# A change to a kernel

A Trainium2 kernel in raw Bass. Each change is traced through the code before it is run; then its result is given, and at the end why.

## The inputs

From the reference program:

~~~python
D_MODEL = 1024
BATCH = 1
SEQ = 512
DEPTH = 1
POOL_WINDOWS = (2, 4, 8, 16)
POOL_GROUPS = len(POOL_WINDOWS)
POOL_GROUP_W = 128
POOL_W = POOL_GROUPS * POOL_GROUP_W
N_HEADS = 8
HEAD_DIM = 64
N_KV_GROUPS = 2
HEADS_PER_GROUP = N_HEADS // N_KV_GROUPS
ATTN_W = N_HEADS * HEAD_DIM
KV_W = N_KV_GROUPS * HEAD_DIM
N_KV_SLOTS = 6
N_NSA_BRANCHES = 3
CMP_BLOCK = 32
CMP_STRIDE = 16
CMP_HIDDEN = 128
SEL_BLOCK = 64
N_SELECT = 16
WINDOW = 512
QUERY_CHUNK = 16
ROPE_THETA = 500000.0
ROT_DIM = HEAD_DIM // 4
N_MERGE = 2
D_FF = 2816
CONV_WIDTH = 3
IN_W = POOL_W + ATTN_W + N_KV_SLOTS * KV_W + N_HEADS * N_NSA_BRANCHES + N_MERGE * D_MODEL
RMS_EPS = 1e-6
NEG_INF = -1e30
SEL_FORCE = 1e9
DEPTH_2 = 2
MIX_WIDTH = D_MODEL
CONV_A_WIDTH = MIX_WIDTH // 4
DIFF_WIDTH = MIX_WIDTH // 2
CONF_WIDTH = MIX_WIDTH - CONV_A_WIDTH - DIFF_WIDTH
N_DIFF_HEADS = 4
DIFF_HEAD_DIM = DIFF_WIDTH // (2 * N_DIFF_HEADS)
DIFF_V_DIM = 2 * DIFF_HEAD_DIM
SHORT_CONV_K = 3
CONF_CONV_K = 31
def setup_inputs(seed=0):
    out = dict(first_inputs(seed))
    for name, value in second_inputs(seed + 1).items():
        if name != "x":
            out[name + "_2"] = value
    return out
def setup_inputs(seed=0):
    import zlib
    import numpy as np
    out = dict(_drawn_inputs(seed))
    spreads = {}
    factors = {'q_norm_g': 8.0,
     'k_norm_g': 8.0,
     'conv_b': 7.972,
     'glu_b_2': 8.0,
     'conf_dw_b_2': 4.279,
     'conf_ln_g_2': 21.213,
     'conf_ln_b_2': 22.175,
     'lam_k1_2': 5.535,
     'lam_k2_2': 8.0,
     'diff_subln_g_2': 5.237,
     'ffn_norm_g_2': 3.651,
     'final_norm_g_2': 7.992}
    for name, (base, spread) in spreads.items():
        noise = np.random.default_rng([zlib.crc32(name.encode()), seed]).standard_normal(out[name].shape)
        drawn = base * np.exp(spread * noise) if base else spread * noise
        out[name] = jnp.asarray(drawn.astype(out[name].dtype))
    for name, factor in factors.items():
        out[name] = (out[name] * factor).astype(out[name].dtype)
    return out
~~~

## The kernel

This version passes the check below. Parts that the changes do not touch are left out, as marked.

~~~python
from contextlib import ExitStack
import numpy as np
import concourse.bass as bass
from concourse import mybir
ALU = mybir.AluOpType
ACT = mybir.ActivationFunctionType
AX = mybir.AxisListType
F32 = mybir.dt.float32
F32R = mybir.dt.float32r
BF16 = mybir.dt.bfloat16
I32 = mybir.dt.int32
P = 128
S = 512
NT = S // P
D = 1024
KD = D // P
FF = 2816
KF = FF // P
CB = 8
DOWN_CHUNKS = -(-KF // CB)
N_CMP = (S - 32) // 16 + 1
LAYERS = 2
EPS = 1e-6
# ... lines 24 to 40 left out
C = {}
# ... lines 42 to 44 left out
    C[_name] = _at
    _at += _n
NC = _at
T_IN, N_IN = 15, 15
T_MIX, N_MIX = 3 * KD, 4 * KD
T_OUT = KD
T_UP = 2 * KF
# ... lines 52 to 55 left out
T_LAYER = T_LIN + T_OUT + T_UP + T_DOWN
N_LAYER = T_LIN + T_OUT + T_UP + KD
T_ALL = T_BLOCK1 + LAYERS * T_LAYER
assert T_LAYER % 2 == 0 and N_LAYER % 2 == 0
U_BLOCK1, U_LAYER = 9, 8
NU = 16
class Count:
    def __init__(self, const, terms=()):
        self.const, self.terms = const, tuple(terms)
    def __add__(self, n):
        return Count(self.const + n, self.terms)
    def loop(self, reg, step):
        return Count(self.const, self.terms + ((reg, step),))
    def half(self):
        assert all(s % 2 == 0 for _, s in self.terms)
        return Count(self.const // 2, [(r, s // 2) for r, s in self.terms])
    def even(self):
        assert all(s % 2 == 0 for _, s in self.terms)
        return self.const % 2
    def value(self, times=1):
        v = self.const * times
        for r, s in self.terms:
            v = r * (s * times) + v
        return v
    def low(self):
        return self.const
def wait(eng, sem, count, times=1):
    if count.low() > 0:
        eng.wait_ge(sem, count.value(times))
def build(nc, x, positions, positions2, weights, par1, par2, consts, masks, w1, w2, pool_w, out):
    ctx = ExitStack()
    with ctx:
# ... lines 88 to 96 left out
        def sem(name):
            return ctx.enter_context(nc.semaphore(name))
        xs = sb("xs", [P, KD, S])
# ... lines 100 to 102 left out
        wh = sb("wh", [P, 2, CB * P], F32R)
        wl = sb("wl", [P, 2, CB * P], F32R)
        cst = sb("cst", [P, NC])
        msk = sb("msk", [P, 2 * P + 256], BF16)
        pr1 = sb("pr1", [P, NP1])
        pr2 = sb("pr2", [P, LAYERS * NP2])
        par = sb("par", [P, NP2])
        cos = sb("cos", [P, S])
        sin = sb("sin", [P, S])
        cos2 = sb("cos2", [P, S])
        sin2 = sb("sin2", [P, S])
# ... lines 114 to 119 left out
        def big(name, unit, shape, dt=F32):
            size = int(np.prod(shape[1:])) * 4
            assert unit * UNIT + size <= 44 * UNIT, name
            return at(name, shape, dt, BIG + unit * UNIT)
# ... lines 124 to 129 left out
        pairs = sb("pairs", [P, S])
        assert top[0] <= nc.sbuf_usable_end, (top[0], nc.sbuf_usable_end)
        ident = cst[:, C["ident"]:C["ident"] + P]
        rot1 = cst[:, C["rot1"]:C["rot1"] + P]
# ... lines 134 to 136 left out
        halves = cst[:, C["halves"]:C["halves"] + 2]
# ... lines 138 to 140 left out
        def c1(name, i=0):
            return pr1[:, P1[name] + i:P1[name] + i + 1]
# ... lines 143 to 162 left out
        kcf = small2[:, 224:256]
        vcf = small2[:, 256:288]
        kct = small2[:, 288:320]
        csq = small2[:, 320:352]
        cyn = small2[:, 352:384]
        ctm = small2[:, 384:416]
        hid = small2[:, 416:480].rearrange("p (g n) -> p g n", g=2)
        kvraw = big("kvraw", 0, [P, 2, S])
        kk = big("kk", 2, [P, 2, S])
        vt = big("vt", 4, [P, 2, NT, P])
        qall = big("qall", 6, [P, 4, S])
        qcur = big("qcur", 10, [P, S])
        cmp_p = big("cmp_p", 11, [P, 8, 32])
# ... lines 176 to 183 stand in the diff
        pol = big("pol", 32, [P, 4, S], F32R)
        nh = big("nh", 36, [P, 4, S], F32R)
# ... lines 186 to 188 left out
        hh = big("hh", 0, [P, KF, S], F32R)
        hl = big("hl", KF, [P, KF, S], F32R)
# ... lines 191 to 199 left out
        lvc = big("lvc", 23, [P, NT, P])
        lp = big("lp", 24, [P, 2, 2, S])
        lpt = big("lpt", 28, [P, NT, S])
        lo_ = big("lo_", 32, [P, 4, S])
        ca = big("ca", 36, [P, 2, S])
# ... lines 205 to 229 stand in the diff
        tile_out = sem("tile_out")
        xh_ready = sem("xh_ready")
        xl_ready = sem("xl_ready")
        stat_ready = sem("stat_ready")
        root_ready = sem("root_ready")
        recip_ready = sem("recip_ready")
        bc_ready = sem("bc_ready")
        bc_read = sem("bc_read")
        sq_ready = sem("sq_ready")
        rot_in = sem("rot_in")
        rot_ready = sem("rot_ready")
        rot_read = sem("rot_read")
        tr_ready = sem("tr_ready")
        tr_read = sem("tr_read")
        sine_done = sem("sine_done")
# ... lines 245 to 254 left out
        R = ready
        block = ctx.enter_context(nc.Block())
        def cols(start, n):
            return slice(start, start + n) if isinstance(start, int) else bass.ds(start, n)
        def raw_slot(t):
            v = t.value()
            return raw[:, cols((v % 4) * (CB * P), CB * P)]
# ... lines 262 to 279 stand in the diff
                    sp.wait_ge(lo_ready, t - 3)
                sp.dma_start(raw[:, (t % 4) * CB * P:(t % 4 + 1) * CB * P], weights[source])\
# ... lines 282 to 295 stand in the diff
                    src = weights[bass.ds(chunk, 1), :, :].rearrange("o p c -> (o p) c")
# ... lines 297 to 303 stand in the diff
                sp.dma_start(out[m], ybuf[:, m % 2, :]).then_inc(stored[m % 2], 16)
            for i in range(2):
                sp.wait_ge(stored[i], 16 * (KD // 2))
        @block.gpsimd
        def _(pool):
            def rest(t):
                v = t.value()
                two = cols((v % 2) * (CB * P), CB * P)
# ... lines 312 to 315 left out
            with pool.Fori(0, T_ALL + 2) as t:
                rest(Count(0).loop(t, 1))
        @block.tensor
        def _(pe):
            mm = pe.matmul
            def tile(t, n, kh, kl, blocks=CB, blk0=0, first=True, last=True, count=True, feed=None, mid=None):
                s, b = t.even(), G[n.even()]
                if first:
# ... lines 324 to 339 stand in the diff
                if count:
                    i.then_inc(chunk_done, 1)
            def xk(t, n, feed=None, mid=None):
                tile(t, n, lambda k: xh[:, k, :], lambda k: xl[:, k, :], feed=feed, mid=mid)
            def stats(u, src, cols_, n=P, per=1, tiles=NT, start=lambda i: True):
                for i in range(tiles):
                    lists = src(i)
                    for a, s_ in enumerate(lists):
                        x_ = mm(STAT[0:n, per * i:per * (i + 1)], s_, cols_, start=a == 0, stop=a == len(lists) - 1)
                x_.then_inc(stat_ready, 1)
            def spread(u, src, n=P, tiles=NT, width=S):
                pe.wait_ge(recip_ready, (u + 1).value())
                wait(pe, bc_read, u)
# ... lines 353 to 363 stand in the diff
            pool_of = {11: 0, 12: 1, 13: 2, 14: 3}
            def head_stats(n):
                u = Count(norm_of[n])
                pe.wait_ge(sq_ready, norm_of[n])
                wait(pe, root_ready, u)
                stats(u, lambda i: [sq[:, 0, i * P:(i + 1) * P]], halves, per=2)
            def head_spread(n):
                spread(Count(norm_of[n]), lambda i: pairs[:, i * P:(i + 1) * P])
            def rotate(n):
                pe.wait_ge(rot_in, rot_of[n] + 1)
                if rot_of[n]:
                    pe.wait_ge(rot_read, rot_of[n])
                mm(ROT[:, :], rot1, tmp[:, rot_of[n] % 2, :], start=True, stop=True).then_inc(rot_ready, 1)
            def turn(n):
                pe.wait_ge(tile_out, n + 1)
                if tr_of[n]:
                    pe.wait_ge(tr_read, tr_of[n])
                for i in range(NT):
                    x_ = pe.transpose(TR[:, i * P:(i + 1) * P], ybuf[:, n % 2, i * P:(i + 1) * P], ident)
                x_.then_inc(tr_ready, 1)
            def pool_mix(g):
# ... lines 385 to 440 stand in the diff
            TB = [STAT, BC]
            pe.wait_ge(tile_out, N_IN)
            pe.wait_ge(R["pool_lo"], 4)
            with pe.Fori(0, 4) as j:
# ... lines 445 to 448 left out
                for g in range(2):
                    s = (TR, OUT)[g]
                    mm(s[:, 0:P], identb, cmp_mask[:, g * P:(g + 1) * P], start=True, stop=False)
                    for i in range(NT):
                        x_ = mm(s[:, i * 32:(i + 1) * 32], qcur[g * 64:(g + 1) * 64, i * P:(i + 1) * P],
# ... lines 454 to 501 left out
            tb, nb = Count(T_IN), Count(N_IN)
            with pe.Fori(0, KD // 2) as r:
                for m in range(2):
                    t, n = (tb + 3 * m).loop(r, 6), (nb + 4 * m).loop(r, 8)
                    xk(t, n)
                    xk(t + 1, n + 1)
                    tile(t + 2, n + 2, lambda k: poh[:, k, :], lambda k: pol[:, k, :], blocks=4, count=False)
                    tile(t + 2, n + 3, lambda k: nh[:, k, :], lambda k: nl[:, k, :], blocks=4, blk0=4)
            def out_and_ffn(tb, nb, ysrc, y_ready, u, feed):
                with pe.Fori(0, KD // 2) as r:
                    pe.wait_ge(y_ready[0], y_ready[1].value())
                    for m in range(2):
# ... lines 514 to 522 stand in the diff
                tb, nb = tb + T_UP, nb + T_UP
# ... lines 524 to 533 stand in the diff
            tb, nb = out_and_ffn(Count(T_IN + T_MIX), Count(N_IN + N_MIX), (mh, ml), (R["mix_lo"], Count(KD)),
                                 Count(8), Count(KD))
            down(tb, nb, Count(KF))
            with pe.Fori(0, LAYERS) as l:
                T = Count(T_BLOCK1).loop(l, T_LAYER)
                N = Count(N_BLOCK1).loop(l, N_LAYER)
                U0 = Count(U_BLOCK1).loop(l, U_LAYER)
                feed = Count(2 * KD).loop(l, 2 * KD)
                L1 = Count(1).loop(l, 1)
                def lam_sum():
                    pe.wait_ge(R["lam_in"], L1.value())
                    mm(POOLB[:, 0:2], ones, lamp, start=True, stop=True).then_inc(R["lam_psum"], 1)
                TRL = Count(3).loop(l, 4)
                def turn_v(i):
                    pe.wait_ge(tile_out, (N + (10 + i + 1)).value())
                    pe.wait_ge(tr_read, (TRL + i).value())
                    for c in range(NT):
                        x_ = pe.transpose(TR[:, c * P:(c + 1) * P], ybuf[:, (10 + i) % 2, c * P:(c + 1) * P], ident)
                    x_.then_inc(tr_ready, 1)
                RO = Count(7).loop(l, 8)
                def rotate_l(i):
                    pe.wait_ge(tile_out, (N + (14 + i + 1)).value())
# ... lines 556 to 570 stand in the diff
                    pe.wait_ge(tile_out, (N + T_LIN).value())
                    pe.wait_ge(rot_read, (RO + 8).value())
# ... lines 573 to 586 left out
                    def turn_l(i):
# ... lines 588 to 590 left out
                        for c in range(i + 1):
                            x_ = pe.transpose(TB[i % 2][:, c * P:(c + 1) * P], lp[:, i % 2, 0, c * P:(c + 1) * P], ident)
# ... lines 593 to 600 left out
                    for c in range(NT):
                        x_ = mm(OUT[:, c * P:S], lvc[:, c, :], lpt[:, c, c * P:S], start=c == 0, stop=c == 3)
# ... lines 603 to 608 left out
                spread(U0 + 1, lambda i: s_recip[:, i:i + 1].to_broadcast([P, P]))
                pe.wait_ge(R["ln_sq"], L1.value())
                ln_stats(U0 + 2, sq)
                spread(U0 + 2, lambda i: s_recip[:, i:i + 1].to_broadcast([P, P]))
                with pe.Fori(0, 4) as h:
                    u = (U0 + 3).loop(h, 1)
                    pe.wait_ge(sq_ready, Count(8).loop(l, 4).loop(h, 1).value())
                    stats(u, lambda i: [sq[:, 0, i * P:(i + 1) * P]], one)
                    spread(u, lambda i: s_recip[:, i:i + 1].to_broadcast([P, P]))
# ... lines 618 to 624 stand in the diff
                return act.activation(o, i, ACT.Copy, scale=scale)
            def head(t):
                s = t.even()
                act.wait_ge(raw_landed[s], (t.half() + 1).value(16))
                wait(act, chunk_done, t + -1)
                copy(wh[:, s, :], raw_slot(t)).then_inc(hi_ready, 1)
            def root(u, n, parts=P, scale=1.0, eps=EPS, plain=False):
                act.wait_ge(stat_ready, (u + 1).value())
                wait(act, recip_ready, u)
                o, i = s_root[0:parts, 0:n], STAT[0:parts, 0:n]
                if plain:
                    copy(o, i, scale=scale).then_inc(root_ready, 1)
                else:
                    act.activation(o, i, ACT.Sqrt, scale=scale, bias=eps_ap(eps)[0:parts, :]).then_inc(root_ready, 1)
# ... lines 639 to 642 left out
            def feed(m, k, g, n):
                if n is not None:
                    act.wait_ge(tile_out, (n + 1).value())
                wait(act, xl_ready, k + -1)
# ... lines 647 to 662 stand in the diff
                act.wait_ge(tile_out, n + 1)
                if 2 <= n < 8:
                    act.activation(sq[:, 0, :], ybuf[:, n % 2, :], ACT.Square).then_inc(sq_ready, 1)
                    root(Count(n - 1), 8, scale=1.0 / 64)
                if 8 <= n < 10:
                    act.wait_ge(tr_ready, n - 7)
                    copy(vt[:, n - 8, :, :].rearrange("p i d -> p (i d)"), TR[:, :]).then_inc(tr_read, 1)
                if n == 10:
# ... lines 671 to 696 stand in the diff
                U = Count(0).loop(j, NU)
# ... lines 698 to 740 left out
            def out_and_ffn(t, n, u, feed0, gain, h0, first_block):
                with act.Fori(0, KD // 2) as r:
                    for m in range(2):
                        tt = (t + m).loop(r, 2)
                        act.wait_ge(chunk_done, (tt + 1).value())
                        head(tt + 2)
                    for m in range(2):
# ... lines 748 to 755 stand in the diff
                with act.Fori(1, KF) as r:
                    for c in range(2):
                        act.wait_ge(chunk_done, (t + (c + 1)).loop(r, 2).value())
                        head((t + (c + 2)).loop(r, 2))
# ... lines 760 to 769 left out
            def down(t, n, feed0, gain):
                with act.Fori(0, KD // 2) as r:
                    for c in range(2 * DOWN_CHUNKS):
                        tt = (t + c).loop(r, 2 * DOWN_CHUNKS)
# ... lines 774 to 784 left out
            with act.Fori(0, LAYERS) as l:
                T = Count(T_BLOCK1).loop(l, T_LAYER)
                N = Count(N_BLOCK1).loop(l, N_LAYER)
                U0 = Count(U_BLOCK1).loop(l, U_LAYER)
                L1 = Count(1).loop(l, 1)
# ... lines 790 to 798 stand in the diff
                        act.wait_ge(tile_out, (N + (n + 1)).value())
                        act.activation(cg[:, n - 2, :], cg[:, n - 2, :], ACT.Sigmoid, bias=c2("glu_b", n))\
                            .then_inc(R["glu_sig"], 1)
                    if 10 <= n < 14:
                        act.wait_ge(tr_ready, Count(3 + n - 10 + 1).loop(l, 4).value())
                        copy(lv[:, :, (n - 10) * P:(n - 9) * P], TR[:, :].rearrange("p (c d) -> p c d", c=NT))\
                            .then_inc(tr_read, 1)
# ... lines 806 to 855 left out
        def _(dve):
# ... lines 857 to 873 left out
            def pair_recips(u, n, parts=P):
                dve.wait_ge(root_ready, (u + 1).value())
                dve.reciprocal(s_recip[0:parts, 0:n], s_root[0:parts, 0:n])
                dve.drain()
                dve.tensor_copy(pairs[0:parts, 0:64 * n].rearrange("p (u d) -> p u d", d=64),
                                s_recip[0:parts, 0:n].unsqueeze(2).to_broadcast([parts, n, 64])).then_inc(recip_ready, 1)
            def x_norm(u):
                recips(u, NT)
                dve.wait_ge(bc_ready, (u + 1).value())
                dve.tensor_copy(rstd[:, :], BC[:, :]).then_inc(bc_read, 1)
                dve.memset(sqacc[:, :], 0.0)
                dve.drain()
            def take(t, n, o, scale=None):
                dve.wait_ge(chunk_done, (t + 1).value())
                b = G[n.even()]
                if scale is None:
                    return tt(o, b[:, :], rstd[:, :], ALU.mult).then_inc(tile_out, 1)
                return mul3(o, b[:, :], scale, rstd[:, :]).then_inc(tile_out, 1)
            def tables(src, pf, an, tu, rd, inv, first):
                two_pi = 2.0 * np.pi
                c1_ = 6.28125
                c2_ = float(np.float32(np.round((two_pi - c1_) * 2 ** 18) / 2 ** 18))
# ... lines 896 to 906 stand in the diff
                    if c:
                        dve.wait_ge(sine_done, first + 1)
                    dve.drain()
                    fma(rd[:, :], tu[:, :], -c1_, an[:, :])
                    dve.drain()
                    fma(rd[:, :], tu[:, :], -c2_, rd[:, :])
                    dve.drain()
                    fma(rd[:, :], tu[:, :], -c3_, rd[:, :])
                    dve.drain()
# ... lines 916 to 921 stand in the diff
            dve.drain()
            dve.memset(small[:, 188:189], EPS)
# ... lines 924 to 940 stand in the diff
                mul3(tmp[:, i % 2, :], ybuf[:, n % 2, :], gain, BC[:, :]).then_inc(bc_read, 1)
                dve.drain()
                tt(tmp3[:, 0:S], tmp[:, i % 2, :], cos[:, :], ALU.mult).then_inc(rot_in, 1)
            def rotated(i, dst):
                dve.wait_ge(rot_ready, i + 1)
                tt(tmp2[:, 0:S], ROT[:, :], sin[:, :], ALU.mult).then_inc(rot_read, 1)
                dve.drain()
                tt(dst, tmp2[:, 0:S], tmp3[:, 0:S], ALU.add)
            dsts = [kk[:, 0, :], kk[:, 1, :]] + [qall[:, c, :] for c in range(4)]
            gains = [c1("sel_g"), c1("win_g")] + [q_g8] * 4
            def pooled(g):
# ... lines 952 to 967 left out
                tt(tmp[:, g % 2, 0:16], small2[:, 480:496], y[:, 0:16], ALU.subtract).then_inc(R["pool_in"], 1)
            def pool_rest(g):
                dve.wait_ge(R["pool_hi"], g + 1)
                stt(out=pol[:, g, :], in0=POOLB[:, :], scalar=c1("pool_scale", g), in1=poh[:, g, :].bitcast(F32),
                    op0=ALU.mult, op1=ALU.subtract).then_inc(R["pool_lo"], 1)
            def blocks(c, pe_name):
                for half in range(2):
# ... lines 975 to 982 stand in the diff
                take(Count(n), Count(n), kvraw[:, n, :] if n < 2 else ybuf[:, n % 2, :])
                if 2 <= n - 2 < 8:
# ... lines 985 to 1007 stand in the diff
            ends = lambda a: a[:, 16:S].rearrange("p (b l) -> p b l", l=16)[:, :, 15]
            tt(ctm[:, 0:31], cyn[:, 0:31], ends(cos), ALU.mult).then_inc(rot_in, 1)
            dve.wait_ge(rot_ready, 7)
# ... lines 1011 to 1016 stand in the diff
                U = Count(0).loop(j, NU)
# ... lines 1018 to 1020 left out
                sc = [b[:, 0:P].rearrange("p (u n) -> p u n", n=32) for b in (TR, OUT)]
# ... lines 1022 to 1026 left out
                for g in range(2):
                    x_ = tt(cmp_p[:, 4 * g:4 * g + 4, :], sc[g],
# ... lines 1029 to 1034 left out
                def scale(u):
# ... lines 1036 to 1274 left out
    def blocks(w):
        k, m = w.shape
        return w.reshape(k // P, P, m // P, P).transpose(2, 0, 1, 3)
# ... lines 1278 to 1307 left out
        ql, kl = (w[:, o:o + 512].reshape(D, 2, 4, 64).transpose(0, 2, 1, 3).reshape(D, 4, P) for o in (768, 1280))
        parts = [w[:, 2304:2816]]
# ... lines 1310 to 1319 left out
    par1 = np.zeros((P, NP1), np.float32)
# ... lines 1321 to 1333 left out
    par2 = np.zeros((P, LAYERS * NP2), np.float32)
# ... lines 1335 to 1351 left out
    consts = np.zeros((P, NC), np.float32)
    consts[:, C["ident"]:C["ident"] + P] = np.eye(P)
    for name, dim, half in (("rot1", 16, 8), ("rot2", 64, 32)):
# ... lines 1355 to 1362 left out
    inv1 = (500000.0 ** (-(np.arange(8) * 2.0 / 16))).astype(np.float32)
    consts[:, C["inv1"]] = np.where(p < 16, inv1[p % 8], 0.0)
    inv2 = np.float32(1) / (np.float32(10000) ** (np.arange(0, 64, 2, dtype=np.float32) / np.float32(64)))
# ... lines 1366 to 1368 left out
    masks = np.zeros((P, 2 * P + 256), np.float32)
# ... lines 1370 to 1376 left out
    masks = masks.astype(ml_dtypes.bfloat16)
    w1 = np.stack([np.concatenate([w.transpose(1, 0, 2)] * 2) for w in g["cmp_w1"][0]])
    w2 = np.stack([np.concatenate([w, w], 1) for w in g["cmp_w2"][0]], 1)
    pool_w = g["pool_w"][0].transpose(1, 0, 2)
# ... lines 1381 to 1393 left out
~~~

## The check

Each version is built for the chip and then run in the instruction-level simulator with its race detector on. The run must end, and the outputs must be finite and agree with the reference within bounds. A version can fail by a data race, a semaphore race, a deadlock, NaN or inf, wrong values, a read of memory that it has not written, or a refusal by the build. The simulator fills memory that was never written with NaN and refuses most reads of bytes that still belong to an earlier tile.

## Change 1, to the kernel above

~~~diff
--- before.py
+++ after.py
@@ -176,8 +176,8 @@
         cmp_pt = big("cmp_pt", 12, [32, 2, S])
         w2t = big("w2t", 14, [P, 2, P])
         poolw = big("poolw", 15, [P, 4, P])
-        w1t = big("w1t", 16, [P, 32, P])
-        blk = big("blk", 24, [P, 32, 31])
+        w1t = [big("w1k", 16, [P, 32, P]), big("w1v", 36, [P, 32, P])]
+        blk = [big("blk_k", 24, [P, 32, 31]), big("blk_v", 28, [P, 32, 31])]
         probs = big("probs", 16, [P, 4, S])
         pt = big("pt", 20, [P, 2, NT, S])
         poh = big("poh", 28, [P, 4, S], F32R)
@@ -205,25 +205,25 @@
         cg = big("cg", 38, [P, 2, S])
         yh = big("yh", 13, [P, KD, S], F32R)
         yl = big("yl", 21, [P, KD, S], F32R)
-        posi = big("posi", 0, [P, S], I32)
-        posf = big("posf", 1, [P, S])
-        ang = big("ang", 2, [P, S])
-        turns = big("turns", 3, [P, S])
-        red = big("red", 4, [P, S])
-        posi2 = big("posi2", 8, [P, S], I32)
-        posf2 = big("posf2", 9, [P, S])
-        ang2 = big("ang2", 10, [P, S])
-        turns2 = big("turns2", 11, [P, S])
-        red2 = big("red2", 12, [P, S])
+        posi = big("posi", 6, [P, S], I32)
+        posf = big("posf", 7, [P, S])
+        ang = big("ang", 8, [P, S])
+        turns = big("turns", 9, [P, S])
+        red = big("red", 10, [P, S])
+        posi2 = big("posi2", 11, [P, S], I32)
+        posf2 = big("posf2", 12, [P, S])
+        ang2 = big("ang2", 13, [P, S])
+        turns2 = big("turns2", 32, [P, S])
+        red2 = big("red2", 33, [P, S])
         bank = [ctx.enter_context(nc.psum_tensor(f"bank{i}", [P, S], F32)) for i in range(8)]
         G = bank[0:2]
         ROT, POOLB, TR, STAT, BC, OUT = bank[2], bank[3], bank[4], bank[5], bank[6], bank[7]
         stored = [sem(f"stored{i}") for i in range(2)]
         raw_landed = [sem(f"raw_landed{i}") for i in range(2)]
-        x_landed = sem("x_landed")
+        x_landed = [sem(f"x_landed{i}") for i in range(2)]
+        gains_landed = sem("gains_landed")
         par_landed = sem("par_landed")
-        pos_landed = sem("pos_landed")
-        w1_landed = sem("w1_landed")
+        late_landed = sem("late_landed")
         hi_ready = sem("hi_ready")
         lo_ready = sem("lo_ready")
         chunk_done = sem("chunk_done")
@@ -262,18 +262,14 @@
         t0 = Count(0)
         @block.sync
         def _(sp):
-            sp.dma_start(cst[:, :], consts).then_inc(par_landed, 16)
-            sp.dma_start(pr1[:, :], par1).then_inc(par_landed, 16)
-            sp.dma_start(xs[:, :, :], x).then_inc(x_landed, 16)
+            sp.dma_start(pr1[:, :], par1).then_inc(gains_landed, 16)
+            for i in range(2):
+                half = slice(i * KD // 2, (i + 1) * KD // 2)
+                sp.dma_start(xs[:, half, :], x[:, half, :]).then_inc(x_landed[i], 16)
             for t in range(2):
                 sp.dma_start(raw[:, t * CB * P:(t + 1) * CB * P], weights[t]).then_inc(raw_landed[t], 16)
-            sp.dma_start(posi[:, :], positions.partition_broadcast(P)).then_inc(pos_landed, 16)
-            sp.dma_start(posi2[:, :], positions2.partition_broadcast(P)).then_inc(pos_landed, 16)
-            sp.dma_start(pr2[:, :], par2).then_inc(par_landed, 16)
-            sp.dma_start(msk[:, :], masks).then_inc(par_landed, 16)
-            sp.dma_start(w2t[:, :, :], w2).then_inc(par_landed, 16)
-            sp.dma_start(poolw[:, :, :], pool_w).then_inc(par_landed, 16)
-            sp.dma_start(w1t[:, :, :], w1[0]).then_inc(w1_landed, 16)
+            sp.dma_start(cst[:, :], consts).then_inc(par_landed, 16)
+            sp.dma_start(posi[:, :], positions.partition_broadcast(P)).then_inc(par_landed, 16)
             def load(t, source):
                 sp.wait_ge(raw_landed[t % 2], 16 * (t // 2))
                 if t >= 4:
@@ -282,14 +278,17 @@
                     .then_inc(raw_landed[t % 2], 16)
             load(2, 2)
             load(3, 3)
-            for t in range(4, 20):
-                load(t, t)
-            sp.wait_ge(R["hid_psum"], 1)
-            sp.dma_start(w1t[:, :, :], w1[1]).then_inc(w1_landed, 16)
-            trips = (T_ALL - 20) // 4
+            for c in range(2):
+                sp.dma_start(w1t[c][:, :, :], w1[c]).then_inc(late_landed, 16)
+            sp.dma_start(posi2[:, :], positions2.partition_broadcast(P)).then_inc(late_landed, 16)
+            sp.dma_start(pr2[:, :], par2).then_inc(late_landed, 16)
+            sp.dma_start(msk[:, :], masks).then_inc(late_landed, 16)
+            sp.dma_start(w2t[:, :, :], w2).then_inc(late_landed, 16)
+            sp.dma_start(poolw[:, :, :], pool_w).then_inc(late_landed, 16)
+            trips = (T_ALL - 4) // 4
             with sp.Fori(0, trips) as r:
                 for c in range(4):
-                    t = Count(20 + c).loop(r, 4)
+                    t = Count(4 + c).loop(r, 4)
                     chunk, landed, split = t.value(), t.half().value(16), (t + -3).value()
                     for v in (landed, split, chunk * (P * CB * P) * 4):
                         sp.compute_val(v)
@@ -297,7 +296,7 @@
                     sp.wait_ge(raw_landed[c % 2], landed)
                     sp.wait_ge(lo_ready, split)
                     sp.dma_start(raw[:, c * CB * P:(c + 1) * CB * P], src).then_inc(raw_landed[c % 2], 16)
-            for t in range(20 + 4 * trips, T_ALL + 2):
+            for t in range(4 + 4 * trips, T_ALL + 2):
                 load(t, t if t < T_ALL else t - T_ALL)
             for m in range(KD):
                 sp.wait_ge(R["out_ready"], m + 1)
@@ -324,16 +323,27 @@
                     wait(pe, tile_out, n + -1)
                 if blk0 == 0:
                     pe.wait_ge(hi_ready, (t + 1).value())
-                for k in range(blocks):
+                early = blocks - 1 if feed is not None else blocks
+                for k in range(early):
                     if feed is not None:
                         pe.wait_ge(xl_ready, (feed + (k + 1)).value())
                     w = wh[:, s, (blk0 + k) * P:(blk0 + k + 1) * P]
                     mm(b[:, :], w, kh(k), start=first and k == 0, stop=False)
                     mm(b[:, :], w, kl(k), start=False, stop=False)
-                if mid is not None:
+                if mid is not None and early == blocks:
                     mid()
                 if blk0 == 0:
                     pe.wait_ge(lo_ready, (t + 1).value())
+                if early < blocks:
+                    k = early
+                    for j in range(early):
+                        mm(b[:, :], wl[:, s, j * P:(j + 1) * P], kh(j), start=False, stop=False)
+                    pe.wait_ge(xl_ready, (feed + blocks).value())
+                    mm(b[:, :], wh[:, s, k * P:(k + 1) * P], kh(k), start=False, stop=False)
+                    mm(b[:, :], wh[:, s, k * P:(k + 1) * P], kl(k), start=False, stop=False)
+                    mm(b[:, :], wl[:, s, k * P:(k + 1) * P], kh(k), start=False, stop=True).then_inc(chunk_done, 1)
+                    mid()
+                    return
                 for k in range(blocks):
                     i = mm(b[:, :], wl[:, s, (blk0 + k) * P:(blk0 + k + 1) * P], kh(k),
                            start=False, stop=last and k == blocks - 1)
@@ -353,11 +363,12 @@
                 for i in range(tiles):
                     x_ = pe.transpose(BC[:, i * P:i * P + n], src(i), ident[0:n, 0:n])
                 x_.then_inc(bc_ready, 1)
-            def x_norm(u, feed):
+            def x_stats(u, feed):
                 pe.wait_ge(xl_ready, (feed + KD).value())
                 stats(u, lambda i: [sqacc[:, i * P:(i + 1) * P]], one)
+            def x_spread(u):
                 spread(u, lambda i: s_recip[:, i:i + 1].to_broadcast([P, P]))
-            pe.wait_ge(par_landed, 16 * 6)
+            pe.wait_ge(par_landed, 16 * 2)
             norm_of = {2: 1, 3: 2, 4: 3, 5: 4, 6: 5, 7: 6}
             rot_of = {n: i for i, n in enumerate((2, 3, 4, 5, 6, 7))}
             tr_of = {8: 0, 9: 1, 10: 2}
@@ -385,56 +396,62 @@
                 pe.wait_ge(R["pool_in"], g + 1)
                 if g:
                     pe.wait_ge(R["pool_lo"], g)
+                else:
+                    pe.wait_ge(R["hid_ready"], 2)
                 mm(POOLB[:, :], poolw[:, g, :], tmp[:, g % 2, :], start=True, stop=True).then_inc(R["pool_psum"], 1)
+            def compress(c):
+                pe.wait_ge(R["blk_ready"], c + 1)
+                if c:
+                    pe.wait_ge(R["hid_ready"], c)
+                for g in range(2):
+                    for l in range(32):
+                        x_ = mm((POOLB, OUT)[g][:, 0:31], w1t[c][g * 64:(g + 1) * 64, l, :],
+                                blk[c][g * 64:(g + 1) * 64, l, :], start=l == 0, stop=l == 31)
+                x_.then_inc(R["hid_psum"], 1)
+            def compress_out(c):
+                pe.wait_ge(R["hid_ready"], c + 1)
+                if c:
+                    pe.wait_ge(R["cmp_copied"], c)
+                mm(STAT[:, 0:62].rearrange("p (g n) -> p g n", g=2), w2t[:, c, :], hid[:, :, 0:31],
+                   start=True, stop=True).then_inc(R["cmp_psum"], 1)
             def after(n):
+                if n == 0:
+                    x_stats(Count(0), Count(0))
+                if n == 1:
+                    x_spread(Count(0))
                 if n - 1 in norm_of:
                     head_stats(n - 1)
                 if n - 2 in rot_of:
                     rotate(n - 2)
                 if n - 1 in tr_of:
                     turn(n - 1)
+                if n == 9:
+                    pe.wait_ge(late_landed, 16 * 7)
+                if n in (9, 10):
+                    compress(n - 9)
+                if n in (11, 12):
+                    compress_out(n - 11)
                 if n - 2 in pool_of:
                     pool_mix(pool_of[n - 2])
+                if n == 13:
+                    pe.wait_ge(sq_ready, 7)
+                    pe.wait_ge(R["cmp_copied"], 2)
+                    mm(STAT[0:32, 0:2], csq, halves, start=True, stop=True).then_inc(stat_ready, 1)
+                if n == 14:
+                    pe.wait_ge(recip_ready, 8)
+                    pe.wait_ge(bc_read, 7)
+                    pe.transpose(BC[:, 0:32], pairs[0:32, 0:P], ident[0:32, 0:32]).then_inc(bc_ready, 1)
+                    pe.wait_ge(tr_read, 3)
+                    pe.transpose(TR[0:32, 0:P], vcf, ident).then_inc(R["vct_psum"], 1)
             for n in range(N_IN):
                 xk(Count(n), Count(n), feed=Count(0) if n == 0 else None, mid=lambda: after(n))
-                if n == 0:
-                    x_norm(Count(0), Count(0))
                 if n - 1 in norm_of:
                     head_spread(n - 1)
+            pe.wait_ge(rot_in, 7)
+            pe.wait_ge(rot_read, 6)
+            mm(ROT[:, 0:32], rot1, cyn, start=True, stop=True).then_inc(rot_ready, 1)
             pool_mix(2)
-            def compress(c):
-                pe.wait_ge(w1_landed, 16 * (c + 1))
-                pe.wait_ge(R["blk_ready"], c + 1)
-                if c:
-                    pe.wait_ge(R["hid_ready"], c)
-                for g in range(2):
-                    for l in range(32):
-                        x_ = mm((ROT, BC)[g][:, 0:31], w1t[g * 64:(g + 1) * 64, l, :],
-                                blk[g * 64:(g + 1) * 64, l, :], start=l == 0, stop=l == 31)
-                x_.then_inc(R["hid_psum"], 1)
-            def compress_out(c):
-                pe.wait_ge(R["hid_ready"], c + 1)
-                if c:
-                    pe.wait_ge(R["cmp_copied"], c)
-                mm(TR[:, 0:62].rearrange("p (g n) -> p g n", g=2), w2t[:, c, :], hid[:, :, 0:31],
-                   start=True, stop=True).then_inc(R["cmp_psum"], 1)
-            pe.wait_ge(rot_read, 6)
-            pe.wait_ge(tr_read, 3)
-            pe.wait_ge(bc_read, 7)
-            compress(0)
             pool_mix(3)
-            compress_out(0)
-            compress(1)
-            compress_out(1)
-            pe.wait_ge(sq_ready, 7)
-            mm(STAT[0:32, 0:2], csq, halves, start=True, stop=True).then_inc(stat_ready, 1)
-            pe.wait_ge(recip_ready, 8)
-            pe.transpose(BC[:, 0:32], pairs[0:32, 0:P],
-                         ident[0:32, 0:32]).then_inc(bc_ready, 1)
-            pe.wait_ge(R["cmp_copied"], 2)
-            pe.transpose(TR[0:32, 0:P], vcf, ident).then_inc(R["vct_psum"], 1)
-            pe.wait_ge(rot_in, 7)
-            mm(ROT[:, 0:32], rot1, cyn, start=True, stop=True).then_inc(rot_ready, 1)
             pe.wait_ge(R["vct_ready"], 1)
             pe.wait_ge(rot_read, 7)
             SB = [G[0], G[1], ROT, POOLB]
@@ -514,9 +531,8 @@
                         tile((tb + m).loop(r, 2), (nb + m).loop(r, 2), lambda k: ysrc[0][:, k, :],
                              lambda k: ysrc[1][:, k, :])
                 tb, nb = tb + T_OUT, nb + KD
-                xk(tb, nb, feed=feed)
-                x_norm(u, feed)
-                xk(tb + 1, nb + 1)
+                xk(tb, nb, feed=feed, mid=lambda: x_stats(u, feed))
+                xk(tb + 1, nb + 1, mid=lambda: x_spread(u))
                 with pe.Fori(0, KF - 1) as r:
                     xk((tb + 2).loop(r, 2), (nb + 2).loop(r, 2))
                     xk((tb + 3).loop(r, 2), (nb + 3).loop(r, 2))
@@ -524,10 +540,11 @@
                 return tb, nb
             def down(tb, nb, h_lo):
                 with pe.Fori(0, KD // 2) as r:
-                    pe.wait_ge(R["h_lo"], h_lo.value())
                     for m in range(2):
                         for c in range(DOWN_CHUNKS):
                             k0 = CB * c
+                            if m == 0:
+                                pe.wait_ge(R["h_lo"], (h_lo + (min(k0 + CB, KF) - KF)).value())
                             tile((tb + (DOWN_CHUNKS * m + c)).loop(r, 2 * DOWN_CHUNKS), (nb + m).loop(r, 2),
                                  lambda k: hh[:, k0 + k, :], lambda k: hl[:, k0 + k, :],
                                  blocks=min(CB, KF - k0), first=c == 0, last=c == DOWN_CHUNKS - 1)
@@ -556,15 +573,17 @@
                     pe.wait_ge(rot_read, (RO + i).value())
                     mm(ROT[:, :], rot2, ybuf[:, (14 + i) % 2, :], start=True, stop=True).then_inc(rot_ready, 1)
                 def after_l(n):
+                    if n == 0:
+                        x_stats(U0, feed)
+                    if n == 1:
+                        x_spread(U0)
+                        lam_sum()
                     if 10 <= n - 1 < 14:
                         turn_v(n - 1 - 10)
                     if 14 <= n - 1 < 22:
                         rotate_l(n - 1 - 14)
                 for n in range(T_LIN):
                     xk(T + n, N + n, feed=feed if n == 0 else None, mid=lambda: after_l(n))
-                    if n == 0:
-                        x_norm(U0, feed)
-                        lam_sum()
                 rotate_l(7)
                 SL = [G[0], G[1], ROT, POOLB]
                 with pe.Fori(0, 4) as h:
@@ -618,7 +637,8 @@
                 tb, nb = out_and_ffn(T + T_LIN, N + T_LIN, (yh, yl), (R["y_lo"], Count(KD).loop(l, KD)), U0 + 7,
                                      Count(3 * KD).loop(l, 2 * KD))
                 down(tb, nb, Count(2 * KF).loop(l, KF))
-            x_norm(Count(U_BLOCK1 + LAYERS * U_LAYER), Count((2 + 2 * LAYERS) * KD))
+            x_stats(Count(U_BLOCK1 + LAYERS * U_LAYER), Count((2 + 2 * LAYERS) * KD))
+            x_spread(Count(U_BLOCK1 + LAYERS * U_LAYER))
         @block.scalar
         def _(act):
             def copy(o, i, scale=1.0):
@@ -647,16 +667,27 @@
                 copy(flat(xh)[:, cols(m * S, S)], flat(xs)[:, cols(m * S, S)], scale=g)
                 act.activation(sq[:, k.even(), :], flat(xs)[:, cols(m * S, S)], ACT.Square).then_inc(xh_ready, 1)
             act.wait_ge(R["zeroed"], 1)
-            act.wait_ge(par_landed, 16 * 6)
-            act.wait_ge(x_landed, 16)
-            head(Count(0))
-            head(Count(1))
+            act.wait_ge(gains_landed, 16)
             for m in range(KD):
+                if m % (KD // 2) == 0:
+                    act.wait_ge(x_landed[m // (KD // 2)], 16)
                 feed(m, Count(m), c1("mix_g", m), None)
-            for n, (o, i) in enumerate(((sin, red), (cos, red), (sin2, red2), (cos2, red2))):
-                act.wait_ge(R["tables"], n + 1)
-                act.activation(o[:, :], i[:, :], ACT.Sin).then_inc(sine_done, 1)
+                if m in (1, 3):
+                    head(Count(m // 2))
             root(Count(0), NT, scale=1.0 / D)
+            def sine(i):
+                o, a = ((sin, red), (cos, red), (sin2, red2), (cos2, red2))[i]
+                act.wait_ge(R["tables"], i + 1)
+                act.activation(o[:, :], a[:, :], ACT.Sin).then_inc(sine_done, 1)
+            def pool_head(g):
+                act.wait_ge(R["pool_psum"], g + 1)
+                copy(poh[:, g, :], POOLB[:, :], scale=c1("pool_scale", g)).then_inc(R["pool_hi"], 1)
+            def hidden_cmp(c):
+                act.wait_ge(R["hid_psum"], c + 1)
+                if c:
+                    act.wait_ge(R["cmp_psum"], c)
+                act.activation(hid[:, 0, 0:31], POOLB[:, 0:31], ACT.Silu)
+                act.activation(hid[:, 1, 0:31], OUT[:, 0:31], ACT.Silu).then_inc(R["hid_ready"], 1)
             for n in range(N_IN):
                 act.wait_ge(chunk_done, n + 1)
                 head(Count(n + 2))
@@ -671,26 +702,23 @@
                     act.wait_ge(tr_ready, 3)
                     act.activation(gates_t, TR[:, :].rearrange("p (i c) -> p i c", i=NT)[:, :, 0:24],
                                    ACT.Sigmoid).then_inc(tr_read, 1)
+                if n in (0, 1):
+                    sine(n)
+                if n in (9, 11):
+                    hidden_cmp((n - 9) // 2)
+                if n in (9, 10):
+                    sine(n - 7)
+                if n == 12:
+                    act.wait_ge(R["cmp_copied"], 1)
+                    act.activation(csq, kcf, ACT.Square).then_inc(sq_ready, 1)
+                if n == 13:
+                    root(Count(7), 2, parts=32, scale=1.0 / 64)
                 if n >= 13:
-                    g = n - 13
-                    act.wait_ge(R["pool_psum"], g + 1)
-                    copy(poh[:, g, :], POOLB[:, :], scale=c1("pool_scale", g)).then_inc(R["pool_hi"], 1)
-            act.wait_ge(R["pool_psum"], 3)
-            copy(poh[:, 2, :], POOLB[:, :], scale=c1("pool_scale", 2)).then_inc(R["pool_hi"], 1)
-            act.wait_ge(R["hid_psum"], 1)
-            act.activation(hid[:, 0, 0:31], ROT[:, 0:31], ACT.Silu)
-            act.activation(hid[:, 1, 0:31], BC[:, 0:31], ACT.Silu).then_inc(R["hid_ready"], 1)
-            act.wait_ge(R["pool_psum"], 4)
-            copy(poh[:, 3, :], POOLB[:, :], scale=c1("pool_scale", 3)).then_inc(R["pool_hi"], 1)
-            act.wait_ge(R["hid_psum"], 2)
-            act.wait_ge(R["cmp_psum"], 1)
-            act.activation(hid[:, 0, 0:31], ROT[:, 0:31], ACT.Silu)
-            act.activation(hid[:, 1, 0:31], BC[:, 0:31], ACT.Silu).then_inc(R["hid_ready"], 1)
-            act.wait_ge(R["cmp_copied"], 1)
-            act.activation(csq, kcf, ACT.Square).then_inc(sq_ready, 1)
-            root(Count(7), 2, parts=32, scale=1.0 / 64)
+                    pool_head(n - 13)
             act.wait_ge(R["vct_psum"], 1)
             copy(vct, TR[0:32, 0:P]).then_inc(R["vct_ready"], 1)
+            pool_head(2)
+            pool_head(3)
             TB = [STAT, BC]
             SB = [G[0], G[1], ROT, POOLB]
             with act.Fori(0, 4) as j:
@@ -748,8 +776,8 @@
                         feed(r * 2 + m, (feed0 + m).loop(r, 2), gain("ffn_g", r, m), (n + m).loop(r, 2))
                 t, n = t + T_OUT, n + KD
                 act.wait_ge(chunk_done, (t + 1).value())
+                root(u, NT, scale=1.0 / D)
                 head(t + 2)
-                root(u, NT, scale=1.0 / D)
                 act.wait_ge(chunk_done, (t + 2).value())
                 head(t + 3)
                 hidden(n, h0, 0, first_block)
@@ -790,9 +818,10 @@
                 act.wait_ge(R["par_ready"], L1.value())
                 for n in range(T_LIN):
                     act.wait_ge(chunk_done, (T + (n + 1)).value())
+                    if n == 0:
+                        root(U0, NT, scale=1.0 / D)
                     head(T + (n + 2))
                     if n == 0:
-                        root(U0, NT, scale=1.0 / D)
                         act.wait_ge(R["lam_psum"], L1.value())
                         act.activation(lame, POOLB[:, 0:2], ACT.Exp).then_inc(R["lam_exp"], 1)
                     if n in (2, 3):
@@ -896,11 +925,14 @@
                 c3_ = float(two_pi - c1_ - c2_)
                 magic = 1.5 * 2 ** 23
                 lim = 3.1415925
-                dve.tensor_copy(pf[:, :], src[:, :])
-                dve.drain()
-                ts(an[:, :], pf[:, :], inv, None, ALU.mult)
-                dve.drain()
                 for c in range(2):
+                    if c == 0:
+                        dve.tensor_copy(pf[:, :], src[:, :])
+                        dve.drain()
+                        ts(an[:, :], pf[:, :], inv, None, ALU.mult)
+                    else:
+                        yield
+                    dve.drain()
                     ts(tu[:, :], an[:, :], 1.0 / two_pi, 0.25 * c, ALU.mult, ALU.add)
                     dve.drain()
                     ts(tu[:, :], tu[:, :], magic, magic, ALU.add, ALU.subtract)
@@ -916,6 +948,7 @@
                     ts(rd[:, :], rd[:, :], float(np.pi / 2) * c, lim, ALU.add, ALU.min)
                     dve.drain()
                     ts(rd[:, :], rd[:, :], -lim, None, ALU.max).then_inc(R["tables"], 1)
+                yield
             dve.memset(small[:, :], 0.0)
             dve.memset(small2[:, :], 0.0)
             dve.memset(sqacc[:, :], 0.0)
@@ -924,17 +957,17 @@
             dve.memset(small[:, 189:190], LN_EPS)
             dve.drain()
             dve.memset(tmp2[:, :], 0.0).then_inc(R["zeroed"], 1)
-            dve.wait_ge(par_landed, 16 * 6)
-            dve.wait_ge(x_landed, 16)
+            dve.wait_ge(gains_landed, 16)
             for m in range(KD):
+                if m % (KD // 2) == 0:
+                    dve.wait_ge(x_landed[m // (KD // 2)], 16)
                 dve.drain()
                 feed(m, Count(m), c1("mix_g", m))
             ts(q_g8, c1("q_g"), 0.125, None, ALU.mult)
-            dve.wait_ge(pos_landed, 32)
-            tables(posi, posf, ang, turns, red, cst[:, C["inv1"]:C["inv1"] + 1], 0)
-            tables(posi2, posf2, ang2, turns2, red2, cst[:, C["inv2"]:C["inv2"] + 1], 2)
             x_norm(Count(0))
-            dve.wait_ge(sine_done, 4)
+            dve.wait_ge(par_landed, 32)
+            tables1 = tables(posi, posf, ang, turns, red, cst[:, C["inv1"]:C["inv1"] + 1], 0)
+            tables2 = tables(posi2, posf2, ang2, turns2, red2, cst[:, C["inv2"]:C["inv2"] + 1], 2)
             def normed(n, gain):
                 i = n - 2
                 dve.wait_ge(bc_ready, n)
@@ -975,8 +1008,14 @@
                     v = kvraw[:, c, 16 * half:16 * half + 16 * N_CMP].rearrange("p (b l) -> p l b", l=16)
                     e = pr1[:, P1[pe_name] + 16 * half:P1[pe_name] + 16 * half + 16].unsqueeze(2)\
                         .to_broadcast([P, 16, N_CMP])
-                    x_ = tt(blk[:, 16 * half:16 * half + 16, :], v, e, ALU.add)
+                    x_ = tt(blk[c][:, 16 * half:16 * half + 16, :], v, e, ALU.add)
                 x_.then_inc(R["blk_ready"], 1)
+            def copy_cmp(c):
+                dve.wait_ge(R["cmp_psum"], c + 1)
+                for g in range(2):
+                    x_ = dve.tensor_copy((kcf, vcf)[c][g * 64:(g + 1) * 64, 0:31],
+                                         STAT[g * 64:(g + 1) * 64, g * 31:g * 31 + 31])
+                x_.then_inc(R["cmp_copied"], 1)
             for n in range(N_IN):
                 if 2 <= n - 1 < 8:
                     pair_recips(Count(n - 2), 8)
@@ -985,23 +1024,25 @@
                     rotated(n - 4, dsts[n - 4])
                 if 2 <= n - 1 < 8:
                     normed(n - 1, gains[n - 3])
-                if n == 10:
+                if n < 2:
+                    next(tables1)
+                if n == 2:
+                    dve.drain()
                     blocks(0, "pe_k")
+                    blocks(1, "pe_v")
+                    dve.wait_ge(sine_done, 2)
+                if n in (9, 10):
+                    dve.wait_ge(late_landed, 16 * 7)
+                    next(tables2)
                 if n >= 11:
                     dve.drain()
                     pooled(n - 11)
+                if n in (11, 12):
+                    copy_cmp(n - 11)
                 if n >= 13:
                     pool_rest(n - 13)
-            pool_rest(2)
-            dve.wait_ge(R["hid_psum"], 1)
-            blocks(1, "pe_v")
-            pool_rest(3)
-            for c, dst in enumerate((kcf, vcf)):
-                dve.wait_ge(R["cmp_psum"], c + 1)
-                for g in range(2):
-                    x_ = dve.tensor_copy(dst[g * 64:(g + 1) * 64, 0:31], TR[g * 64:(g + 1) * 64, g * 31:g * 31 + 31])
-                x_.then_inc(R["cmp_copied"], 1)
-            pair_recips(Count(7), 2, parts=32)
+                if n == 13:
+                    pair_recips(Count(7), 2, parts=32)
             dve.wait_ge(bc_ready, 8)
             mul3(cyn[:, 0:32], kcf, c1("cmp_g"), BC[:, 0:32]).then_inc(bc_read, 1)
             dve.drain()
@@ -1011,6 +1052,9 @@
             tt(csq[:, 0:31], ROT[:, 0:31], ends(sin), ALU.mult)
             dve.drain()
             tt(kct[:, 0:31], csq[:, 0:31], ctm[:, 0:31], ALU.add).then_inc(rot_read, 1)
+            pool_rest(2)
+            pool_rest(3)
+            dve.wait_ge(sine_done, 4)
             dve.drain()
             SB = [G[0], G[1], ROT, POOLB]
             with dve.Fori(0, 4) as j:
~~~

### Trace

1. Hunks in order.
- Buffers: `w1t` and `blk` become pairs (units 16-23 and 36-43; 24-25 and 28-29). The angle buffers move to units 6-13, 32 and 33.
- Semaphores: `x_landed[2]`, `gains_landed`, `late_landed` replace `x_landed`, `pos_landed`, `w1_landed`.
- SP: DMAs reordered; the weight loop starts at t=4.
- PE `tile`: with `feed`, the last block's three products come last, then `mid()`. `x_norm` splits into `x_stats` and `x_spread`.
- PE block 1: `compress` (POOLB, OUT) and `compress_out` (STAT) move into tiles 9-12; key stats and spread into 13-14.
- PE later: `h_lo` waits per chunk; `lam_sum` in tile 1.
- ACT: heads between feeds, `sine`, `hidden_cmp` and `pool_head` in the loop, `root` before `head`.
- DVE: `tables` becomes a generator; `blocks` at n=2, `copy_cmp` at n=11 and 12, `pair_recips(7)` at n=13.

2. DMA counts. `par_landed` gets `cst` and `posi`, 32; PE waits `16 * 2`, DVE waits 32. `late_landed` gets 2+5=7 DMAs; PE and DVE both wait `16 * 7`. `gains_landed` gets one DMA, and ACT and DVE wait 16 before `c1("mix_g", m)`. Each half of x has its own semaphore, waited at m=0 and m=4. The Trainium skill's DMA page warns that intermediate counts prove nothing; every wait here asks for the full total, so none can be met by a mixture.

3. Weight loop. t=4: `landed` is 2*16=32, `split` is 1, slot 0. t=5: 5//2=2 gives 32 on semaphore 1, slot 1. On trip 1, c=0: t=8, landed 64, split 5. The tail begins at 4+4*trips and `load` uses `t // 2` and `t - 3`, the same formulas. Seven late DMAs stand before t=4 but wait on nothing.

4. Does a late DMA or moved buffer overlap a live one? A unit is 2048 bytes. w1k is 16384 bytes, units 16-23; w1v ends exactly at 44, which the assertion allows. Each blk is 3968 bytes, two units. blk_v shares 28-29 with `poh`. `poh[:, 0, :]` is written by `pool_head(0)` after `pool_psum` 1, and `pool_mix(0)` waits `hid_ready` 2, hence `hid_psum` 2, when `compress(1)` has read blk_v. Closed.

5. Unit 33 holds red2 and is `pol[:, 1, :]`. `pool_rest(1)` waits `pool_hi` 2, produced by ACT after `sine(3)` in its strict FIFO. Unit 32 (turns2) is DVE's own, last used at n=10. Units 6-9 are qall: `dsts[2]` is first written at n=6, while tables1 ended at n=1 and DVE waits `sine_done` 2 at n=2. Unit 10 (qcur) and units 11-13 (cmp_p, cmp_pt) serve the later attention loop.

6. Generator. The first `next(tables1)` runs c=0, increments `tables` to 1, then yields on entering c=1. The second resumes with a drain, waits `sine_done` 1 and raises `tables` to 2. ACT `sine(0)` and `sine(1)` stand at n=0,1. tables2 does the same at 9 and 10 with `sine_done` 3 met by ACT's `sine(2)`. The first read of cos is `normed` at n=3, after the wait at n=2.

7. Start of tile 0. ACT issues heads 0 and 1 after feeds 1 and 3, then waits for `stat_ready` 1. PE does k=0..6, waits `lo_ready` 1, multiplies seven `wl` blocks, waits `xl_ready` 8, does block 7's three products, then `x_stats`. All 24 products are present, with one start and one stop. Tile 1 has `hi_ready` 2 already and `wait(pe, tile_out, 0)` is skipped, so it reaches `x_spread(0)` and DVE can finish rstd before `take(0)`. No cycle arises.

8. Compression. blk pieces read kvraw 0 and 1 at n=2 behind a drain, after takes 0 and 1; `pe_k` and `pe_v` are in pr1, which landed. PE tile 9: late wait, `blk_ready` 1, POOLB/OUT. ACT n=9 reads them, `hid_ready` 1; PE tile 10 waits that before overwriting. Tile 11 writes STAT: its last reader, root 6, is covered because `head_spread(7)` waited `recip_ready` 7. ACT n=11 waits `hid_psum` 2 and `cmp_psum` 1, so hid is not overwritten early. Tile 12 waits `hid_ready` 2 and `cmp_copied` 1 (DVE n=11, needing only tile 11).

9. Tiles 13-14. Tile 13 `pool_mix(0)` needs `pool_in` 1 and `hid_ready` 2, then `sq_ready` 7 (ACT n=12) and `cmp_copied` 2 (DVE n=12). None depends on chunk 14. ACT n=13: root 7, then `pool_head(0)`; DVE n=13: `pool_rest(0)`, then `pair_recips(7)`. PE tile 14 needs `pool_lo` 1, `recip_ready` 8, `bc_read` 7 (1+6) and `tr_read` 3: all earlier. The scratch waits inside `pooled` are in left-out lines.

10. After the loop. DVE finishes `pool_rest(1)` (`pool_hi` 2, from `pool_mix(1)` in tile 14), then increments `rot_in` to 7. PE waits 7 and rotates before `pool_mix(2)`; `pool_mix(3)` waits `pool_lo` 3, which DVE gives after `rot_ready` 7. ACT copies vct first, whose `vct_psum` came in tile 14. Could DVE's rewrite of csq race PE's read? `rot_ready` 7 follows that matmul on PE, in program order as the TensorE page gives it. That closes the question.

11. Later layers. The output loop's last `head(tt+2)` covers `tb+1`, so tile tb+1 has its weights before ACT stops in `root`. Tile tb+1 needs `tile_out` of tiles before tb only; `take(tb)` waiting for rstd is therefore harmless. In the layer input, `lam_sum` moves to tile 1 and ACT's `lam_psum` wait follows `head(T+2)`; tile 1 needs head(T+1), already issued.

12. `down`. Offsets with KF=22: 8-22=-14, 16-22=-6, 0. Block 1 waits 8, 16, 22; layer 0 waits 30, 38, 44, which is 22 plus the same counts. The read blocks are k0..k0+7, matching counts if increments come in k order; the last wait covers all for m=1 and later trips. The G bank reuse is still held by `tile_out`. The producing lines are left out.

13. The riskiest new access is `pool_head(0)` writing `poh` over blk_v while POOLB was also the compress bank; `pe.wait_ge(R["hid_ready"], 2)` closes both. No printed line supplies a fault, so the forecast is that the run ends with agreeing outputs.

Verdict before the run: it passes the check (chance of passing: 85 in 100).

### Result

The version passed the check.

## Why change 1 passed

A near version read memory that it had not written, or went out of bounds:

~~~text
RuntimeError: Attempt to read data for sbuf tensor posi_114 (id: 71) accessed memory that's potentially conflicting with
  - kvraw_74 (line 91, 
~~~

From that version to this one:

~~~diff
--- before.py
+++ after.py
@@ -206,14 +206,14 @@
         yh = big("yh", 13, [P, KD, S], F32R)
         yl = big("yl", 21, [P, KD, S], F32R)
-        posi = big("posi", 0, [P, S], I32)
-        posf = big("posf", 1, [P, S])
-        ang = big("ang", 2, [P, S])
-        turns = big("turns", 3, [P, S])
-        red = big("red", 4, [P, S])
-        posi2 = big("posi2", 10, [P, S], I32)
-        posf2 = big("posf2", 11, [P, S])
-        ang2 = big("ang2", 12, [P, S])
-        turns2 = big("turns2", 13, [P, S])
-        red2 = big("red2", 32, [P, S])
+        posi = big("posi", 6, [P, S], I32)
+        posf = big("posf", 7, [P, S])
+        ang = big("ang", 8, [P, S])
+        turns = big("turns", 9, [P, S])
+        red = big("red", 10, [P, S])
+        posi2 = big("posi2", 11, [P, S], I32)
+        posf2 = big("posf2", 12, [P, S])
+        ang2 = big("ang2", 13, [P, S])
+        turns2 = big("turns2", 32, [P, S])
+        red2 = big("red2", 33, [P, S])
         bank = [ctx.enter_context(nc.psum_tensor(f"bank{i}", [P, S], F32)) for i in range(8)]
         G = bank[0:2]
~~~

The risky place is the deferred table work. The old kernel ran both `tables(...)` calls before any `take`, so `posi` could sit at unit 0, under `kvraw`. Now the first `next(tables1)` runs at n=0, after `take(Count(n), Count(n), kvraw[:, n, :] if n < 2 ...)` has written `kvraw` block 0.

In the near version `posi` was still `big("posi", 0, ...)`. The generator body starts only at `next`, so its first act, `dve.tensor_copy(pf[:, :], src[:, :])`, read bytes that block 0 of `kvraw` had overwritten. The message names exactly that pair. Order on the engine cannot help there, because the data is already gone.

The passing version puts `posi`, `posf`, `ang` and `turns` at units 6-9, the space of `qall`, whose first write is `rotated(2, dsts[2])` at n=6. `tables1` finishes at n=1, and `dve.wait_ge(sine_done, 2)` at n=2 also covers ACT's reads of `red` at unit 10. The second set uses 11-13, 32 and 33. Unit 33 is reused by `pol[:, 1, :]` only after `pool_hi` 2, which ACT raises after `sine(3)`.

The deciding rule comes from the message and the check: the simulator refuses most reads of a tensor once an overlapping tensor has written its bytes, until the tensor itself is written again. The overlap and the order come from the code.

The trace in hindsight. Step 5 decided it: "`dsts[2]` is first written at n=6, while tables1 ended at n=1". With step 6 it covers the danger the near version met, though neither names `kvraw` as the tensor the buffers had to leave, and step 13 ranks `poh` over blk_v as the riskiest access instead. One detail is false: step 12 gives the blocks read as k0..k0+7, but the last chunk has `min(CB, KF - k0)` = 6 blocks, 16 to 21; its wait counts are right. Steps 9 and 12 leaned on left-out lines, the scratch waits inside `pooled` and the producers of `h_lo`; the pass settles both for the simulator only, and a chip was not run.

To carry over. When work on aliased scratch buffers is deferred into a later loop, for instance by turning a function into a generator, check each buffer's input and temporaries against every tensor sharing their bytes that is written before the new point of use.
